# A change to a kernel

A Trainium2 kernel in raw Bass. Each change is traced through the code before it is run; then its result is given, and at the end why.

## The inputs

From the reference program:

~~~python
D_MODEL = 1024
BATCH = 1
SEQ = 2048
DEPTH = 1
DEC_BATCH = 8
DEC_SEQ = 4
PAST_LEN = 16384
PAGE_SIZE = 128
N_META = 16
D_MIX = D_MODEL
D_POOL = D_MIX // 2
D_REC = D_MIX - D_POOL
POOL_WINDOWS = (2, 4, 8, 16)
N_POOL_GROUPS = len(POOL_WINDOWS)
POOL_GROUP = D_POOL // N_POOL_GROUPS
POOL_BUF = max(POOL_WINDOWS) - 1
REC_HEAD_F = 128
N_REC_HEADS = D_REC // REC_HEAD_F
REC_HEAD_I = D_REC // N_REC_HEADS
REC_CHUNK = 64
D_FF = 2816
CONV_W = 3
D_IN = D_POOL + 4 * D_REC
EPS = 1e-6
kernel_name = 'hymba_pool_hgrn2_convffn_step'
_drawn_inputs = setup_inputs
def setup_inputs(seed: int = 0) -> dict:
    key = jax.random.key(seed)
    ks = jax.random.split(key, 21)
    nrm = lambda k, shape, s: jax.random.normal(k, shape, jnp.float32) * s
    return {
        'x_prompt': nrm(ks[0], (BATCH, SEQ, D_MODEL), 1.0),
        'x_sample': nrm(ks[1], (DEC_BATCH, DEC_SEQ, D_MODEL), 1.0),
        'state_pool': nrm(ks[2], (DEPTH, DEC_BATCH, POOL_BUF, D_POOL), 1.0),
        'state_rec': nrm(ks[3], (DEPTH, DEC_BATCH, N_REC_HEADS, REC_HEAD_F, REC_HEAD_I), 0.3),
        'state_conv': nrm(ks[4], (DEPTH, DEC_BATCH, CONV_W - 1, D_FF), 1.0),
        'meta_tokens': nrm(ks[5], (N_META, D_MODEL), 1.0),
        'norm1_g': 1.0 + nrm(ks[6], (DEPTH, D_MODEL), 0.02),
        'w_in': nrm(ks[7], (DEPTH, D_MODEL, D_IN), D_MODEL ** -0.5),
        'w_pool': nrm(ks[8], (DEPTH, N_POOL_GROUPS, POOL_GROUP, POOL_GROUP), POOL_GROUP ** -0.5),
        'pool_scale': 1.0 + nrm(ks[9], (DEPTH, D_POOL), 0.02),
        'lb_raw': nrm(ks[10], (DEPTH, D_REC), 0.1),
        'rec_norm_g': 1.0 + nrm(ks[11], (DEPTH, REC_HEAD_I), 0.02),
        'w_out': nrm(ks[12], (DEPTH, D_MIX, D_MODEL), D_MIX ** -0.5),
        'norm2_g': 1.0 + nrm(ks[13], (DEPTH, D_MODEL), 0.02),
        'w_a': nrm(ks[14], (DEPTH, D_MODEL, D_FF), D_MODEL ** -0.5),
        'w_b': nrm(ks[15], (DEPTH, D_MODEL, D_FF), D_MODEL ** -0.5),
        'conv_w': nrm(ks[16], (DEPTH, CONV_W, D_FF), CONV_W ** -0.5),
        'conv_b': nrm(ks[17], (DEPTH, D_FF), 0.01),
        'w_down': nrm(ks[18], (DEPTH, D_FF, D_MODEL), D_FF ** -0.5),
        'final_g': 1.0 + nrm(ks[19], (D_MODEL,), 0.02),
    }
def setup_inputs(seed=0):
    import zlib
    import numpy as np
    out = dict(_drawn_inputs(seed))
    spreads = {}
    factors = {'meta_tokens': 4.452,
     'pool_scale': 5.268,
     'rec_norm_g': 6.982,
     'norm2_g': 2.751,
     'conv_b': 8.0,
     'final_g': 2.843}
    for name, (base, spread) in spreads.items():
        noise = np.random.default_rng([zlib.crc32(name.encode()), seed]).standard_normal(out[name].shape)
        drawn = base * np.exp(spread * noise) if base else spread * noise
        out[name] = __import__('jax').numpy.asarray(drawn.astype(out[name].dtype))
    for name, factor in factors.items():
        out[name] = (out[name] * factor).astype(out[name].dtype)
    return out
~~~

## The kernel

This version passes the check below. Parts that the changes do not touch are left out, as marked.

~~~python
from contextlib import ExitStack, contextmanager
import numpy as np
import concourse.bass as bass
from concourse import mybir
F32 = mybir.dt.float32
F32R = mybir.dt.float32r
ALU = mybir.AluOpType
ACT = mybir.ActivationFunctionType
P = 128
D_MODEL = 1024
SEQ = 2048
DEC_BATCH = 8
DEC_SEQ = 4
N_META = 16
D_POOL = 512
POOL_BUF = 15
HEADS = 4
D_FF = 2816
EPS = 1e-6
Q_SCALE = float(P) ** -0.5
WINDOWS = (2, 4, 8, 16)
SAMPLES = DEC_BATCH * DEC_SEQ
HEAD = N_META + SAMPLES
SEQS = 1 + DEC_BATCH
BLOCK = 512
BLOCKS = SEQ // BLOCK
TILES = BLOCK // P
WIDE = HEAD + BLOCK
KD = D_MODEL // P
FT = D_FF // P
UNIT = 1024
UNITS = 96
U_F, U_Q, U_GATE, U_V, U_U, U_OUT, U_UP, U_DOWN = 0, 4, 8, 12, 16, 20, 28, 72
# ... lines 34 to 39 stand in the diff
C_HMASK = C_RESET + WIDE
C_SEQ = C_HMASK + (1 + HEAD_LEVELS) * HEAD
C_COUNT = C_SEQ + SEQS
# ... lines 43 to 70 left out
class Order:
    def __init__(self, engine, sem):
        self.engine, self.sem, self.base, self.n = engine, sem, 0, 0
# ... lines 74 to 79 left out
    def loop(self, lo, hi, marks):
        base, n = self.base, self.n
# ... lines 82 to 85 left out
        self.base, self.n = base, n + (hi - lo) * marks
def trunk_step(nc, x_prompt, x_sample, state_pool, state_rec, state_conv, meta_tokens, vectors, w_in, w_pool,
               rec_norm_g, w_out, w_a, w_b, w_down, final_g, tables,
               y_prompt, y_sample, pool_prompt, rec_prompt, conv_prompt, pool_sample, rec_sample, conv_sample):
    with ExitStack() as ctx:
        def sb(name, shape, dt=F32):
            return ctx.enter_context(nc.sbuf_tensor(name, shape, dt))
        def sem(name):
            return ctx.enter_context(nc.semaphore(name))
# ... lines 95 to 103 stand in the diff
        vec = sb("vec", [P, V_END])
        wp = sb("wp", [P, HEADS, P])
        fg = sb("fg", [P, D_MODEL])
        gn = sb("gn", [P, P])
        state = sb("state", [P, HEADS, P])
# ... lines 109 to 114 left out
        osumsq = sb("osumsq", [P, TILES + 1, HEADS])
        ovar = sb("ovar", [P, (TILES + 1) * HEADS])
        orstd = sb("orstd", [P, (TILES + 1) * HEADS])
# ... lines 118 to 124 stand in the diff
        reset = tab[:, C_RESET:C_RESET + WIDE]
        hmasks = tab[0:HEAD, C_HMASK:C_HMASK + (1 + HEAD_LEVELS) * HEAD]
        gain = [vec[:, V_N1:V_N1 + KD], vec[:, V_N2:V_N2 + KD]]
        def part(at, *shape):
            n = int(np.prod(shape))
            v = arena[:, at:at + n]
            if len(shape) == 2:
                return v.rearrange("p (a b) -> p a b", a=shape[0])
            if len(shape) == 3:
                return v.rearrange("p (a b c) -> p a b c", a=shape[0], b=shape[1])
# ... lines 135 to 141 stand in the diff
        gate = part(6720, TILES + 1, 512)
        v_tok = part(9280, TILES + 1, 512)
# ... lines 144 to 172 stand in the diff
        gelu = part(14372, 2, BLOCK)
        ha_ext = part(15396, 2, SEQS * (2 + N_META))
        hconv = part(15720, 2, SEQS * N_META)
# ... lines 176 to 181 left out
        w_hi_ready, w_ready, unit_done = sem("w_hi_ready"), sem("w_ready"), sem("unit_done")
# ... lines 183 to 194 left out
        f_taken, f_exp, f_sig, f_ln, g_ready = sem("f_taken"), sem("f_exp"), sem("f_sig"), sem("f_ln"), sem("g_ready")
        q_taken, u_taken, gate_taken, v_taken = sem("q_taken"), sem("u_taken"), sem("gate_taken"), sem("v_taken")
# ... lines 197 to 200 left out
        dec_ready, dec_exp, kd_ready, eg_ready, qe_ready, lv_ready = (
            sem("dec_ready"), sem("dec_exp"), sem("kd_ready"), sem("eg_ready"), sem("qe_ready"), sem("lv_ready"))
        a_done, a_masked, at_ready, kdt_done, kdt_ready, o_done, su_done, s_ready = (
            sem("a_done"), sem("a_masked"), sem("at_ready"), sem("kdt_done"), sem("kdt_ready"),
            sem("o_done"), sem("su_done"), sem("s_ready"))
        o_squared, o_gated = sem("o_squared"), sem("o_gated")
        hdec_ready, hdec_exp, hops_ready, ha_done, hat_ready = (
            sem("hdec_ready"), sem("hdec_exp"), sem("hops_ready"), sem("ha_done"), sem("hat_ready"))
        hkdt_done, hkdt_ready, hof_done, hof_ready, ho_done, ho_squared, ho_gated = (
            sem("hkdt_done"), sem("hkdt_ready"), sem("hof_done"), sem("hof_ready"), sem("ho_done"),
            sem("ho_squared"), sem("ho_gated"))
        v_seq_ready, hs_done, hs_ready, rec_stored = (
# ... lines 213 to 223 left out
        x2_ready, hx2_ready, out_ready, hout_ready = (
            sem("x2_ready"), sem("hx2_ready"), sem("out_ready"), sem("hout_ready"))
# ... lines 226 to 231 stand in the diff
            return (half * (TILES + 1) + tile) % 8
        @block.sync
# ... lines 234 to 251 stand in the diff
                        sp.wait_ge(y_stored[t], 16 * b)
# ... lines 253 to 265 stand in the diff
                with sp.Fori(0, FT // 2) as j:
                    for s in range(4):
                        src = (wa, wb)[s % 2]
                        unit(b, s, U_UP + 4 * j + s, raw(s, KD), src[:, :, bass.ds((2 * j + s // 2) * P, P)])
                for n in range(2):
                    cols = slice(n * 512, (n + 1) * 512)
                    with sp.Fori(0, 2) as j:
                        for s in range(4):
                            unit(b, s, U_DOWN + 12 * n + 4 * j + s, raw(s, 2),
                                 wdown[:, bass.ds(8 * j + 2 * s, 2), cols])
                    for s in range(4):
                        k, m = ((16, 2), (18, 2), (20, 1), (21, 1))[s]
                        unit(b, s, U_DOWN + 12 * n + 8 + s, raw(s, 2)[:, 0:m, :], wdown[:, k:k + m, cols])
            def store_y(b):
                for t in range(TILES):
                    sp.wait_ge(out_ready, 4 * b + t + 1)
                    sp.dma_start(y_prompt[bass.ds(b * BLOCK + P * t, P), :], x_tok[:, t, :]).then_inc(y_stored[t], 16)
            sp.dma_start(tab[:, :], tables).then_inc(tab_loaded, 16)
            sp.dma_start(junk[0:V_END, 0:P], vectors).then_inc(vec_loaded, 16)
            for t in range(TILES):
                sp.dma_start(x_tok[:, t, :], x_prompt[P * t:P * (t + 1), :]).then_inc(x_loaded[t], 16)
            sp.dma_start(x_tok[0:N_META, TILES, :], meta_tokens).then_inc(hx_loaded, 16)
            sp.dma_start(x_tok[N_META:HEAD, TILES, :], x_sample).then_inc(hx_loaded, 16)
            sp.dma_start(pool_rows[0:DEC_BATCH * POOL_BUF, :], state_pool.rearrange("n t c -> (n t) c")).then_inc(
# ... lines 290 to 299 left out
            for h in range(HEADS):
                sp.wait_ge(s_ready, BLOCKS * HEADS * TILES)
                sp.dma_start(rec_prompt[h], state[:, h, :]).then_inc(stored, 16)
            sp.wait_ge(last_taken, 1)
            sp.dma_start(pool_prompt, last_rows[0:POOL_BUF, :]).then_inc(stored, 16)
            sp.wait_ge(last_taken, 2)
            sp.dma_start(conv_prompt, conv_rows[0:2, :]).then_inc(stored, 16)
            for t in range(TILES):
                sp.wait_ge(y_stored[t], 16 * BLOCKS)
            sp.wait_ge(stored, 16 * (1 + HEADS + 2))
        @block.gpsimd
        def _(pool):
# ... lines 312 to 319 stand in the diff
                    pool.wait_ge(w_hi_ready, 4 * j + s + 1)
                    nc.gpsimd.tensor_tensor(w_lo[:, s, :], w_raw[:, s, :], w_hi[:, s, :].bitcast(F32),
                                            ALU.subtract).then_inc(w_ready, 1)
            units(0, True)
            with pool.Fori(1, BLOCKS * UNITS // 4) as j:
                units(j, False)
        @block.tensor
        def _(pe):
            def three(out, lhs, rhs, first, last):
                nc.tensor.matmul(out, lhs[0], rhs[0], start=first, stop=False)
# ... lines 330 to 367 left out
            def token_tiles(b, u0, banks, hbank, hd):
                for i in range(4):
                    pe.wait_ge(w_ready, UNITS * b + u0 + i + 1)
                    w = wslot((u0 + i) % 4, 2)
                    for kk in range(2):
                        k = 2 * i + kk
                        first, fin = k == 0, k == KD - 1
                        for t in range(TILES + hd):
                            cols = main(t) if t < TILES else slice(0, HEAD)
                            out = ps[:, banks[t], :] if t < TILES else ps[0:HEAD, hbank, :]
                            last = three(out, (h_hi[:, k, cols], h_lo[:, k, cols]),
# ... lines 379 to 436 stand in the diff
                    pe.wait_ge(hops_ready, h + 1)
# ... lines 438 to 440 left out
                    for l in range(1 + HEAD_LEVELS):
                        out = ps[0:HEAD, 0, l * HEAD:(l + 1) * HEAD]
                        if l == 0:
                            last = nc.tensor.matmul(out, k_t[:, h, 0:HEAD], q_t[:, h, 0:HEAD], start=True, stop=True)
# ... lines 445 to 458 stand in the diff
                    last = nc.tensor.matmul(ps[:, 4, 0:N_META], v_tok[0:HEAD, TILES, hc], ha_t[0:HEAD, 0:N_META],
# ... lines 460 to 463 left out
                    if h:
                        pe.wait_ge(hs_ready, h)
# ... lines 466 to 593 left out
            def down(b, hd):
                for n in range(2):
                    def ktile(i, kk, slot, wk, first, fin):
                        d = 2 * FT * b + FT * n + 2 * i + kk
                        pe.wait_ge(act_lo_ready, d + 1)
                        for t in range(TILES + hd):
                            cols = main(t) if t < TILES else slice(0, HEAD)
                            out = ps[:, bank(n, t), :] if t < TILES else ps[0:HEAD, bank(n, t), :]
                            last = three(out, (act_hi[:, kk, cols], act_lo[:, kk, cols]),
                                         [w[:, slot, wk * 512:(wk + 1) * 512] for w in (w_hi, w_lo)], first, fin)
                        return last
                    def pair(i, slot, first):
                        pe.wait_ge(w_ready, UNITS * b + U_DOWN + 12 * n + i + 1)
                        ktile(i, 0, slot, 0, first, False).then_inc(act0_used, 1)
                        ktile(i, 1, slot, 1, False, False).then_inc(unit_done, 1)
# ... lines 609 to 611 left out
                    with pe.Fori(1, 10) as i:
                        pair(i, i % 4, False)
                    for kk in range(2):
                        pe.wait_ge(w_ready, UNITS * b + U_DOWN + 12 * n + 10 + kk + 1)
                        ktile(10, kk, 2 + kk, 0, False, kk == 1).then_inc(unit_done, 1)
            pe.wait_ge(tab_loaded, 16)
            pe.wait_ge(vec_loaded, 16)
            nc.tensor.transpose(ps[:, 0, 0:V_END], junk[0:V_END, 0:P], ident[0:V_END, 0:V_END]).then_inc(setup_t, 1)
            pe.wait_ge(setup_done, 1)
# ... lines 621 to 624 left out
            pe.wait_ge(x2_ready, 8 * BLOCKS)
# ... lines 626 to 632 left out
        def _(act):
            own = Order(act, act_order)
            def squares(b, w, hd):
# ... lines 636 to 649 left out
                if hd:
# ... lines 651 to 655 left out
                    nc.scalar.activation(junk[0:HEAD, :], x_tok[0:HEAD, TILES, :], ACT.Square,
                                         accum_out=sumsq[0:HEAD, TILES:TILES + 1]).then_inc(hsquared, 1)
# ... lines 658 to 662 left out
            def norm_hi(b, w, hd):
                n = 8 * b + 4 * w
                for t in range(TILES):
                    for half in range(2):
                        act.wait_ge(t32_ready, 2 * (n + t) + half + 1)
                        nc.scalar.copy(h_hi[:, 4 * half:4 * half + 4, main(t)],
                                       t32[:, half, :].rearrange("p (k n) -> p k n", k=4)).then_inc(h_hi_ready, 1)
                if hd:
# ... lines 671 to 676 stand in the diff
                root_guess(var[:, :], rstd[:, :], var_ready, 3 * b + 1, guess_ready)
                norm_hi(b, 0, hd)
                lo = 0 if hd else HEAD
                for h in range(HEADS):
                    act.wait_ge(f_taken, 4 * b + h + 1)
                    nc.scalar.activation(f_u[:, h % 2, lo:WIDE], f_u[:, h % 2, lo:WIDE], ACT.Exp, scale=-1.0).then_inc(
                        f_exp, 1)
                    act.wait_ge(f_sig, 4 * b + h + 1)
                    nc.scalar.activation(f_u[:, h % 2, lo:WIDE], f_u[:, h % 2, lo:WIDE], ACT.Ln).then_inc(f_ln, 1)
                for h in range(HEADS):
                    act.wait_ge(unit_done, UNITS * b + U_Q + h + 1)
# ... lines 688 to 693 stand in the diff
                for t in range(TILES):
                    nc.scalar.activation(gate[:, t, :], ps[:, 4 + t, :], ACT.Silu).then_inc(gate_taken, 1)
                nc.scalar.preload_act_table_set("natural_log_exp_and_others")
                act.wait_ge(unit_done, UNITS * b + U_V + 4)
                if hd:
                    nc.scalar.copy(v_tok[0:HEAD, TILES, :], ps[0:HEAD, 4, :])
                for t in range(TILES):
                    nc.scalar.copy(v_tok[:, t, :], ps[:, t, :]).then_inc(v_taken, 1)
# ... lines 702 to 723 left out
                if hd:
# ... lines 725 to 730 left out
                    for h in range(HEADS):
# ... lines 732 to 737 left out
                        act.dma_start(s0, state_rec[:, h].rearrange("n d v -> d n v")).then_inc(rec_state_loaded, 16)
                        act.wait_ge(hdec_ready, h + 1)
                        nc.scalar.activation(h_dec[:, :, :], h_dec[:, :, :], ACT.Exp).then_inc(hdec_exp, 1)
                        act.wait_ge(hkdt_done, h + 1)
                        nc.scalar.copy(kd_tok[0:HEAD, 0, :], ps[0:HEAD, 5, 0:P]).then_inc(hkdt_ready, 1)
                        act.wait_ge(hof_done, h + 1)
                        nc.scalar.copy(o_feat, ps[:, 4, 0:HEAD]).then_inc(hof_ready, 1)
# ... lines 745 to 776 stand in the diff
                    nc.scalar.copy(h_hi[:, 4:8, main(t)], ps[:, t % 2, :].rearrange("p (k n) -> p k n", k=4)).then_inc(
# ... lines 778 to 879 left out
        def _(dve):
# ... lines 881 to 1044 left out
            def head_attention():
# ... lines 1046 to 1052 left out
                for h in range(HEADS):
# ... lines 1054 to 1064 left out
                    last = v.tensor_copy(h_dec[:, 1, :], g)
                    for l in range(HEAD_LEVELS):
# ... lines 1067 to 1074 stand in the diff
                                             HEAD if 2 ** l < DEC_SEQ else N_META)
                    last.then_inc(hops_ready, 1)
# ... lines 1077 to 1087 left out
                    gt = gate[0:HEAD, TILES, h * P:(h + 1) * P]
# ... lines 1089 to 1098 left out
            def exponents(out, g, half, size):
                o = out[:, 0:size].rearrange("p (n t) -> p n t", t=2 * half)
                gg = g[:, 0:size].rearrange("p (n t) -> p n t", t=2 * half)
                bb = gg[:, :, half - 1:half].broadcast_to([P, size // (2 * half), half])
                v.tensor_tensor(o[:, :, 0:half], bb, gg[:, :, 0:half], ALU.subtract)
                return v.tensor_tensor(o[:, :, half:2 * half], gg[:, :, half:2 * half], bb, ALU.subtract)
            def level_operand(out, e, k, q, half, size):
                def halves(t):
                    t = t[:, 0:size].rearrange("p (n t) -> p n t", t=2 * half)
                    return t[:, :, 0:half], t[:, :, half:2 * half]
# ... lines 1109 to 1178 stand in the diff
                if hd:
# ... lines 1180 to 1182 left out
                for t in (list(range(TILES)) if not hd else [TILES] + list(range(TILES))):
                    rows = slice(0, P) if t < TILES else slice(0, HEAD)
                    for h in range(HEADS):
                        gt = gate[rows, t, h * P:(h + 1) * P]
# ... lines 1187 to 1287 left out
                    v.scalar_tensor_tensor(out=x, in0=x, scalar=rstd[0:HEAD, TILES:TILES + 1], in1=fg[0:HEAD, :],
                                           op0=ALU.mult, op1=ALU.mult).then_inc(hout_ready, 1)
# ... lines 1290 to 1298 stand in the diff
                norm(b, 1, hd)
# ... lines 1300 to 1307 left out
            raw = vec[:, V_LB:V_LB + HEADS]
# ... lines 1309 to 1353 left out
~~~

## The check

Each version is built for the chip and then run in the instruction-level simulator with its race detector on. The run must end, and the outputs must be finite and agree with the reference within bounds. A version can fail by a data race, a semaphore race, a deadlock, NaN or inf, wrong values, a read of memory that it has not written, or a refusal by the build. The simulator fills memory that was never written with NaN and refuses most reads of bytes that still belong to an earlier tile. The race detector takes semaphore waits and drains, with what follows from them, as order. Queue order serves between TensorE's matmuls and transposes, except in the row-tile case below; on another engine it does not order a compute instruction's write after an earlier compute instruction's read, whatever the distance. It also counts as data races, when nothing orders them, two engines on one PSUM bank and 32-partition quadrant, reads included; two matmuls from different row tiles of one tiling mode into one bank and quadrant; and two Pool instructions in which different Q7 cores both read or both write the same 16 partitions, the cores being counted from each operand's start partition. A wait on an engine's compute instruction covers its earlier compute instructions. Most reads of SBUF or PSUM bytes last written under another tensor's name are refused, padding included.

## Change 1, to the kernel above

~~~diff
--- before.py
+++ after.py
@@ -34,6 +34,7 @@
 LEVELS = 7
 HEAD_LEVELS = 4
 EXT = POOL_BUF + N_META
+AHEAD = {TILES * (h - 1) - 1 + n: (h, (2 * n, 2 * n + 1)) for h in (2, 3) for n in range(4)}
 C_IDENT = 0
 C_MASK = C_IDENT + P
 C_RESET = C_MASK + (1 + LEVELS) * P
@@ -95,9 +96,12 @@
         h_hi = sb("h_hi", [P, KD, WIDE], F32R)
         h_lo = sb("h_lo", [P, KD, WIDE], F32R)
         x_tok = sb("x_tok", [P, TILES + 1, D_MODEL])
-        w_raw = sb("w_raw", [P, 4, UNIT])
+        with nc.sbuf_tensor("w_raw", [P, 4, UNIT], F32) as w_raw:
+            pass
+        w_lo = sb("w_lo", [P, 4, UNIT], F32R)
         w_hi = sb("w_hi", [P, 4, UNIT], F32R)
-        w_lo = sb("w_lo", [P, 4, UNIT], F32R)
+        with nc.sbuf_tensor("pooled", [P, HEADS, WIDE], F32) as pooled:
+            pass
         act_hi = sb("act_hi", [P, 2, WIDE], F32R)
         act_lo = sb("act_lo", [P, 2, WIDE], F32R)
         tab = sb("tab", [P, C_END])
@@ -118,7 +122,8 @@
         ortmp = sb("ortmp", [P, (TILES + 1) * HEADS])
         lb = sb("lb", [P, 4, HEADS])
         o_junk = sb("o_junk", [P, P])
-        arena = sb("arena", [P, 19704])
+        g_end = sb("g_end", [P, HEADS, TILES])
+        arena = sb("arena", [P, 23776])
         ps = ctx.enter_context(nc.psum_tensor("ps", [P, 8, 512], F32))
         ident = tab[:, C_IDENT:C_IDENT + P]
         masks = tab[:, C_MASK:C_MASK + (1 + LEVELS) * P]
@@ -135,7 +140,7 @@
             return v
         xn = part(12320, 2, D_MODEL)
         t32 = part(14368, 2, 512)
-        junk = part(18680, D_MODEL)
+        junk = part(22752, D_MODEL)
         q_t = part(0, HEADS, WIDE)
         k_t = part(2240, HEADS, WIDE)
         g_t = part(4480, HEADS, WIDE)
@@ -144,29 +149,29 @@
         f_u = part(11840, 2, WIDE)
         f_low = part(12960, 2, WIDE)
         f_r = part(14080, WIDE)
-        u_ext = part(11840, 2, POOL_BUF + BLOCK)
-        u_sum = part(12894, 2, POOL_BUF + BLOCK)
-        pooled = part(13948, HEADS, WIDE)
-        hu_ext = part(16188, SEQS, EXT)
-        hu_sum = part(16467, 2, SEQS * EXT)
-        pool_rows = part(17025, 512)
-        u_rows = part(17537, HEADS * SAMPLES)
-        pool_in = part(17665, HEADS * DEC_BATCH * POOL_BUF)
-        m_lv = part(11840, LEVELS, BLOCK)
-        dec = part(15424, 2, BLOCK)
-        a_all = part(16448, (1 + LEVELS) * P)
-        a_t = part(17472, 2, P)
-        kd = part(17728, WIDE)
-        qe = part(18288, WIDE)
-        kd_tok = part(18848, 2, P)
-        eg = part(19104, WIDE)
-        s0 = part(11840, DEC_BATCH, P)
-        v_seq = part(12864, SEQS, P)
-        h_lv = part(14016, HEAD_LEVELS, HEAD)
-        h_dec = part(14208, 2 + HEAD_LEVELS, HEAD)
-        ha_all = part(14496, (1 + HEAD_LEVELS) * HEAD)
-        ha_t = part(14736, HEAD)
-        o_feat = part(14784, HEAD)
+        m_lv = [part(11840, LEVELS, BLOCK), part(15424, LEVELS, BLOCK)]
+        dec = part(19008, 2, BLOCK)
+        u_sum = part(19008, 2, POOL_BUF + BLOCK)
+        u_ext = part(20062, 2, POOL_BUF + BLOCK)
+        a_all = part(20062, (1 + LEVELS) * P)
+        a_t = part(21116, 2, P)
+        kd_tok = part(21372, 2, P)
+        kd = part(21628, 2, BLOCK)
+        qe = part(22652, 2, BLOCK)
+        hu_ext = part(15424, SEQS, EXT)
+        hu_sum = part(15703, 2, SEQS * EXT)
+        pool_rows = part(16261, 512)
+        u_rows = part(16773, HEADS * SAMPLES)
+        pool_in = part(16901, HEADS * DEC_BATCH * POOL_BUF)
+        s0 = part(15424, DEC_BATCH, P)
+        v_seq = part(16448, SEQS, P)
+        h_lv = part(17600, HEAD_LEVELS, HEAD)
+        h_dec = part(17792, 2 + HEAD_LEVELS, HEAD)
+        ha_all = part(18080, (1 + HEAD_LEVELS) * HEAD)
+        ha_t = part(18320, HEAD)
+        o_feat = part(18368, HEAD)
+        h_kd = part(18416, HEAD)
+        h_qe = part(18464, HEAD)
         acts = part(0, FT, WIDE)
         a_ext = part(12320, 2, 2 + BLOCK)
         conv = part(13348, 2, BLOCK)
@@ -226,6 +231,8 @@
         y_stored = [sem(f"y_stored{t}") for t in range(TILES)]
         stored, last_t, last_taken = sem("stored"), sem("last_t"), sem("last_taken")
         block = ctx.enter_context(nc.Block())
+        def win(w):
+            return slice(w * P, (w + 1) * P)
         def main(t):
             return slice(HEAD + P * t, HEAD + P * (t + 1))
         def bank(half, tile):
@@ -234,18 +241,18 @@
         def _(sp):
             def unit(b, slot, u, dst, src):
                 if not (isinstance(b, int) and isinstance(u, int) and b == 0 and u < 4):
-                    sp.wait_ge(w_ready, b * UNITS + u - 3)
+                    sp.wait_ge(unit_done, b * UNITS + u - 3)
                 sp.dma_start(dst, src).then_inc(raw_loaded[slot], 16)
             def raw(slot, k):
                 return w_raw[:, slot, :].rearrange("p (k n) -> p k n", k=k)
-            win = w_in.rearrange("(k p) n -> p k n", p=P)
+            w_in_t = w_in.rearrange("(k p) n -> p k n", p=P)
             wout = w_out.rearrange("(k p) n -> p k n", p=P)
             wa = w_a.rearrange("(k p) n -> p k n", p=P)
             wb = w_b.rearrange("(k p) n -> p k n", p=P)
             wdown = w_down.rearrange("(k p) n -> p k n", p=P)
             def body(b):
                 for s in range(4):
-                    unit(b, s, U_F + s, raw(s, KD), win[:, :, 1024 + s * P:1024 + (s + 1) * P])
+                    unit(b, s, U_F + s, raw(s, KD), w_in_t[:, :, 1024 + s * P:1024 + (s + 1) * P])
                 if not isinstance(b, int):
                     store_y(b - 1)
                     for t in range(TILES):
@@ -253,13 +260,13 @@
                         sp.dma_start(x_tok[:, t, :], x_prompt[bass.ds(b * BLOCK + P * t, P), :]).then_inc(
                             x_loaded[t], 16)
                 for s in range(4):
-                    unit(b, s, U_Q + s, raw(s, KD), win[:, :, 512 + s * P:512 + (s + 1) * P])
+                    unit(b, s, U_Q + s, raw(s, KD), w_in_t[:, :, 512 + s * P:512 + (s + 1) * P])
                 for s in range(4):
-                    unit(b, s, U_GATE + s, raw(s, 2), win[:, 2 * s:2 * s + 2, 2048:2560])
+                    unit(b, s, U_GATE + s, raw(s, 2), w_in_t[:, 2 * s:2 * s + 2, 2048:2560])
                 for s in range(4):
-                    unit(b, s, U_V + s, raw(s, 2), win[:, 2 * s:2 * s + 2, 1536:2048])
+                    unit(b, s, U_V + s, raw(s, 2), w_in_t[:, 2 * s:2 * s + 2, 1536:2048])
                 for s in range(4):
-                    unit(b, s, U_U + s, raw(s, KD), win[:, :, s * P:(s + 1) * P])
+                    unit(b, s, U_U + s, raw(s, KD), w_in_t[:, :, s * P:(s + 1) * P])
                 for n in range(2):
                     for s in range(4):
                         unit(b, s, U_OUT + 4 * n + s, raw(s, 2), wout[:, 2 * s:2 * s + 2, n * 512:(n + 1) * 512])
@@ -312,8 +319,6 @@
             def units(j, first):
                 for s in range(4):
                     pool.wait_ge(raw_loaded[s], 16 * (j + 1))
-                    if not first:
-                        pool.wait_ge(unit_done, 4 * j + s - 3)
                     pool.sem_inc(w_slot_free, 1)
                     nc.gpsimd.tensor_scalar(w_hi[:, s, :], w_raw[:, s, :], 1.0, 1.0, ALU.mult, ALU.mult).then_inc(
                         w_hi_ready, 1)
@@ -379,58 +384,55 @@
                                          (w[0][:, kk, :], w[1][:, kk, :]), first, fin)
                     last.then_inc(unit_done, 1)
             def attention(b):
-                for h in range(HEADS):
-                    base = 16 * b + 4 * h
-                    hc = slice(h * P, (h + 1) * P)
-                    def scores(w):
-                        n = base + w
-                        if h == 0 and w == 0:
-                            pe.wait_ge(g_ready, 4 * b + HEADS)
-                        if w == 0:
-                            pe.wait_ge(lv_ready, LEVELS * (4 * b + h + 1))
-                        if not (isinstance(n, int) and n < 2):
-                            pe.wait_ge(a_masked, n - 1)
-                        c = main(w)
-                        wc = slice(w * P, (w + 1) * P)
-                        for l in range(1 + LEVELS):
-                            out = ps[:, 2 * (w % 2) + l // 4, (l % 4) * P:(l % 4 + 1) * P]
-                            if l == 0:
-                                last = nc.tensor.matmul(out, k_t[:, h, c], q_t[:, h, c], start=True, stop=True)
-                            else:
-                                last = nc.tensor.matmul(out, m_lv[:, l - 1, wc], m_lv[:, l - 1, wc],
-                                                        start=True, stop=True)
-                        last.then_inc(a_done, 1)
-                    def kd_transposed(w):
-                        n = base + w
-                        if w == 0:
-                            pe.wait_ge(kd_ready, 4 * b + h + 1)
-                            pe.wait_ge(qe_ready, 4 * b + h + 1)
-                        if not (isinstance(n, int) and n < 1):
-                            pe.wait_ge(kdt_ready, n)
-                        nc.tensor.transpose(ps[:, 5, 0:P], kd[:, main(w)], ident).then_inc(kdt_done, 1)
-                    def outputs(w):
-                        n = base + w
-                        o = ps[:, (4, 7)[w % 2], 0:P]
-                        pe.wait_ge(at_ready, n + 1)
-                        if not (isinstance(n, int) and n < 2):
-                            pe.wait_ge(o_squared, n - 1)
-                            pe.wait_ge(o_gated, n - 1)
-                        nc.tensor.matmul(o, a_t[:, w % 2, :], v_tok[:, w, hc], start=True, stop=False)
-                        if not (isinstance(n, int) and n < 1):
-                            pe.wait_ge(s_ready, n)
-                        nc.tensor.matmul(o, qe[:, main(w)], state[:, h, :], start=False, stop=True).then_inc(o_done, 1)
-                        pe.wait_ge(kdt_ready, n + 1)
-                        nc.tensor.matmul(ps[:, 6, 0:P], kd_tok[:, w % 2, :], v_tok[:, w, hc], start=True,
-                                         stop=True).then_inc(su_done, 1)
-                    scores(0)
-                    scores(1)
-                    kd_transposed(0)
-                    for w in range(TILES):
-                        if w + 1 < TILES:
-                            kd_transposed(w + 1)
-                        outputs(w)
-                        if w + 2 < TILES:
-                            scores(w + 2)
+                def scores(i):
+                    h, w, n = i // TILES, i % TILES, 16 * b + i
+                    if i == 0:
+                        pe.wait_ge(g_ready, 4 * b + HEADS)
+                    if w == 0:
+                        pe.wait_ge(lv_ready, LEVELS * (4 * b + h + 1))
+                    if not (isinstance(n, int) and n < 2):
+                        pe.wait_ge(a_masked, n - 1)
+                    c = main(w)
+                    for l in range(1 + LEVELS):
+                        out = ps[:, 2 * (i % 2) + l // 4, win(l % 4)]
+                        if l == 0:
+                            last = nc.tensor.matmul(out, k_t[:, h, c], q_t[:, h, c], start=True, stop=True)
+                        else:
+                            m = m_lv[h % 2][:, l - 1, win(w)]
+                            last = nc.tensor.matmul(out, m, m, start=True, stop=True)
+                    last.then_inc(a_done, 1)
+                def kd_transposed(i):
+                    h, w, n = i // TILES, i % TILES, 16 * b + i
+                    if w == 0:
+                        pe.wait_ge(kd_ready, 4 * b + h + 1)
+                        pe.wait_ge(qe_ready, 4 * b + h + 1)
+                    if not (isinstance(n, int) and n < 1):
+                        pe.wait_ge(kdt_ready, n)
+                    nc.tensor.transpose(ps[:, 5, 0:P], kd[:, h % 2, win(w)], ident).then_inc(kdt_done, 1)
+                def outputs(i):
+                    h, w, n = i // TILES, i % TILES, 16 * b + i
+                    hc = win(h)
+                    o = ps[:, (4, 7)[i % 2], 0:P]
+                    pe.wait_ge(at_ready, n + 1)
+                    if not (isinstance(n, int) and n < 2):
+                        pe.wait_ge(o_squared, n - 1)
+                        pe.wait_ge(o_gated, n - 1)
+                    nc.tensor.matmul(o, a_t[:, i % 2, :], v_tok[:, w, hc], start=True, stop=False)
+                    if not (isinstance(n, int) and n < 1):
+                        pe.wait_ge(s_ready, n)
+                    nc.tensor.matmul(o, qe[:, h % 2, win(w)], state[:, h, :], start=False, stop=True).then_inc(o_done, 1)
+                    pe.wait_ge(kdt_ready, n + 1)
+                    nc.tensor.matmul(ps[:, 6, 0:P], kd_tok[:, i % 2, :], v_tok[:, w, hc], start=True,
+                                     stop=True).then_inc(su_done, 1)
+                scores(0)
+                scores(1)
+                kd_transposed(0)
+                for i in range(HEADS * TILES):
+                    if i + 1 < HEADS * TILES:
+                        kd_transposed(i + 1)
+                    outputs(i)
+                    if i + 2 < HEADS * TILES:
+                        scores(i + 2)
             def head_attention():
                 for h in range(HEADS):
                     hc = slice(h * P, (h + 1) * P)
@@ -445,14 +447,14 @@
                         else:
                             last = nc.tensor.matmul(out, h_lv[:, l - 1, :], h_lv[:, l - 1, :], start=True, stop=True)
                     last.then_inc(ha_done, 1)
-                    nc.tensor.transpose(ps[0:HEAD, 5, 0:P], kd[:, 0:HEAD], ident).then_inc(hkdt_done, 1)
+                    nc.tensor.transpose(ps[0:HEAD, 5, 0:P], h_kd, ident).then_inc(hkdt_done, 1)
                     pe.wait_ge(hat_ready, h + 1)
                     pe.wait_ge(rec_state_loaded, 16 * (h + 1))
                     if h:
                         pe.wait_ge(hof_ready, h)
                     for n in range(DEC_BATCH):
                         c = N_META + n * DEC_SEQ
-                        nc.tensor.matmul(ps[:, 4, c:c + DEC_SEQ], s0[:, n, :], qe[:, c:c + DEC_SEQ], start=n == 0,
+                        nc.tensor.matmul(ps[:, 4, c:c + DEC_SEQ], s0[:, n, :], h_qe[:, c:c + DEC_SEQ], start=n == 0,
                                          stop=False, skip_group_check=True)
                     nc.tensor.matmul(ps[:, 4, N_META:HEAD], v_tok[0:HEAD, TILES, hc], ha_t[0:HEAD, N_META:HEAD],
                                      start=False, stop=True, skip_group_check=True)
@@ -671,6 +673,17 @@
                     act.wait_ge(ht32_ready, w + 1)
                     nc.scalar.copy(h_hi[:, :, 0:HEAD], t32[:, 0, 0:KD * HEAD].rearrange("p (k n) -> p k n", k=KD)
                                    ).then_inc(hh_hi_ready, 1)
+            def decays(b, h, steps):
+                for i in steps:
+                    act.wait_ge(dec_ready, 8 * (4 * b + h) + i + 1)
+                    nc.scalar.activation(dec[:, i % 2, :], dec[:, i % 2, :], ACT.Exp).then_inc(dec_exp, 1)
+                    if i == LEVELS:
+                        g = g_t[:, h, HEAD:WIDE]
+                        if not (isinstance(b, int) and h == 0):
+                            act.wait_ge(s_ready, 16 * b if h < 2 else 16 * b + 4 * (h - 1))
+                        nc.scalar.activation(g_end[:, h, :], g.rearrange("p (w t) -> p w t", t=P)[:, :, P - 1],
+                                             ACT.Exp)
+                        nc.scalar.activation(qe[:, h % 2, :], g, ACT.Exp).then_inc(eg_ready, 1)
             def body(b, hd):
                 nc.scalar.preload_act_table_set("natural_log_exp_and_others")
                 squares(b, 0, hd)
@@ -688,6 +701,10 @@
                     if hd:
                         nc.scalar.activation(q_t[:, h, 0:HEAD], ps[:, 2 + h % 2, 0:HEAD], ACT.Silu)
                     nc.scalar.activation(q_t[:, h, HEAD:WIDE], ps[:, h % 2, :], ACT.Silu).then_inc(q_taken, 1)
+                nc.scalar.preload_act_table_set("natural_log_exp_and_others")
+                for h in range(1 if hd else 2):
+                    decays(b, h, range(1 + LEVELS))
+                nc.scalar.preload_act_table(ACT.Silu)
                 act.wait_ge(unit_done, UNITS * b + U_GATE + 4)
                 if hd:
                     nc.scalar.activation(gate[0:HEAD, TILES, :], ps[0:HEAD, 2, :], ACT.Silu)
@@ -745,32 +762,27 @@
                         act.wait_ge(ho_done, h + 1)
                         if h:
                             act.wait_ge(ho_squared, h)
-                        nc.scalar.activation(junk[0:HEAD, 0:P], ps[0:HEAD, 7, 0:P], ACT.Square,
+                        nc.scalar.activation(o_junk[0:HEAD, :], ps[0:HEAD, 7, 0:P], ACT.Square,
                                              accum_out=osumsq[0:HEAD, TILES, h:h + 1]).then_inc(ho_squared, 1)
                         act.wait_ge(hs_ready, h + 1)
                         act.dma_start(rec_sample[:, h].rearrange("n d v -> d n v"), s0).then_inc(rec_stored, 16)
                     act.wait_ge(rec_stored, 16 * HEADS)
                     act.wait_ge(ho_squared, HEADS)
-                for h in range(HEADS):
-                    step = 8 * (4 * b + h)
-                    for l in range(1 + LEVELS):
-                        act.wait_ge(dec_ready, step + l + 1)
-                        nc.scalar.activation(dec[:, l % 2, :], dec[:, l % 2, :], ACT.Exp).then_inc(dec_exp, 1)
-                        if l == 0:
-                            if not (isinstance(b, int) and h == 0):
-                                act.wait_ge(s_ready, 16 * b + 4 * h)
-                            nc.scalar.activation(eg[:, HEAD:WIDE], g_t[:, h, HEAD:WIDE], ACT.Exp).then_inc(eg_ready, 1)
-                    for w in range(TILES):
-                        n = 16 * b + 4 * h + w
-                        act.wait_ge(kdt_done, n + 1)
-                        if not (isinstance(n, int) and n < 2):
-                            act.wait_ge(su_done, n - 1)
-                        nc.scalar.copy(kd_tok[:, w % 2, :], ps[:, 5, 0:P]).then_inc(kdt_ready, 1)
-                        act.wait_ge(o_done, n + 1)
-                        if not (isinstance(n, int) and n == 0):
-                            act.wait_ge(o_squared, n)
-                        nc.scalar.activation(o_junk[:, :], ps[:, (4, 7)[w % 2], 0:P], ACT.Square,
-                                             accum_out=osumsq[:, w, h:h + 1]).then_inc(o_squared, 1)
+                if hd:
+                    decays(b, 1, range(1 + LEVELS))
+                for i in range(HEADS * TILES):
+                    h, w, n = i // TILES, i % TILES, 16 * b + i
+                    act.wait_ge(kdt_done, n + 1)
+                    if not (isinstance(n, int) and n < 2):
+                        act.wait_ge(su_done, n - 1)
+                    nc.scalar.copy(kd_tok[:, i % 2, :], ps[:, 5, 0:P]).then_inc(kdt_ready, 1)
+                    act.wait_ge(o_done, n + 1)
+                    if not (isinstance(n, int) and n == 0):
+                        act.wait_ge(o_squared, n)
+                    nc.scalar.activation(o_junk[:, :], ps[:, (4, 7)[i % 2], 0:P], ACT.Square,
+                                         accum_out=osumsq[:, w, h:h + 1]).then_inc(o_squared, 1)
+                    if i in AHEAD:
+                        decays(b, *AHEAD[i])
                 root_guess(ovar[:, :], orstd[:, :], ovar_ready, b + 1, oguess_ready)
                 for t in range(TILES):
                     act.wait_ge(yt_done, 4 * b + t + 1)
@@ -1067,8 +1079,8 @@
                         last = exponents(h_dec[:, 2 + l, :], g, 2 ** l, HEAD if 2 ** l < DEC_SEQ else N_META)
                     last.then_inc(hdec_ready, 1)
                     dve.wait_ge(hdec_exp, h + 1)
-                    v.tensor_tensor(kd[:, 0:HEAD], k, h_dec[:, 0, :], ALU.mult)
-                    v.scalar_tensor_tensor(out=qe[:, 0:HEAD], in0=q, scalar=Q_SCALE, in1=h_dec[:, 1, :], op0=ALU.mult,
+                    v.tensor_tensor(h_kd, k, h_dec[:, 0, :], ALU.mult)
+                    v.scalar_tensor_tensor(out=h_qe, in0=q, scalar=Q_SCALE, in1=h_dec[:, 1, :], op0=ALU.mult,
                                            op1=ALU.mult)
                     for l in range(HEAD_LEVELS):
                         last = level_operand(h_lv[:, l, :], h_dec[:, 2 + l, :], k, q, 2 ** l,
@@ -1109,70 +1121,74 @@
                 (ol, orr), (el, er) = halves(out), halves(e)
                 v.tensor_tensor(ol, halves(k)[0], el, ALU.mult)
                 return v.tensor_tensor(orr, halves(q)[1], er, ALU.mult)
+            def exponent(b, h, i):
+                g = g_t[:, h, HEAD:WIDE]
+                if i == 1:
+                    if not (isinstance(b, int) and h == 0):
+                        dve.wait_ge(kd_ready, 4 * b + h)
+                elif not (isinstance(b, int) and h == 0 and i == 0):
+                    dve.wait_ge(lv_ready, LEVELS * (4 * b + h) + max(i - 1, 0))
+                if i == LEVELS:
+                    gw = g.rearrange("p (w t) -> p w t", t=P)
+                    v.tensor_tensor(dec[:, i % 2, :].rearrange("p (w t) -> p w t", t=P),
+                                    gw[:, :, P - 1:P].broadcast_to([P, TILES, P]), gw, ALU.subtract).then_inc(dec_ready, 1)
+                else:
+                    exponents(dec[:, i % 2, :], g, 2 ** i, BLOCK).then_inc(dec_ready, 1)
+            def operand(b, h, i):
+                q, k = q_t[:, h, HEAD:WIDE], k_t[:, h, HEAD:WIDE]
+                n = 16 * b + (0 if h < 2 else 4 * (h - 1))
+                if i in (0, LEVELS) and not (isinstance(n, int) and n == 0):
+                    dve.wait_ge(su_done if i else a_done, n)
+                dve.wait_ge(dec_exp, 8 * (4 * b + h) + i + 1)
+                if i < LEVELS:
+                    level_operand(m_lv[h % 2][:, i, :], dec[:, i % 2, :], k, q, 2 ** i, BLOCK).then_inc(lv_ready, 1)
+                    return
+                v.tensor_tensor(kd[:, h % 2, :], k, dec[:, i % 2, :], ALU.mult).then_inc(kd_ready, 1)
+                dve.wait_ge(eg_ready, 4 * b + h + 1)
+                v.scalar_tensor_tensor(out=qe[:, h % 2, :], in0=q, scalar=Q_SCALE, in1=qe[:, h % 2, :], op0=ALU.mult,
+                                       op1=ALU.mult).then_inc(qe_ready, 1)
+            def operands(b, h):
+                dve.wait_ge(q_taken, 4 * b + 4)
+                exponent(b, h, 0)
+                for i in range(1 + LEVELS):
+                    if i < LEVELS:
+                        exponent(b, h, i + 1)
+                    operand(b, h, i)
             def attention(b):
-                M = slice(HEAD, WIDE)
-                for h in range(HEADS):
-                    g, q, k = g_t[:, h, M], q_t[:, h, M], k_t[:, h, M]
-                    gw = g.rearrange("p (w t) -> p w t", t=P)
-                    step = 8 * (4 * b + h)
-                    n = 16 * b + 4 * h
-                    def exponent(l):
-                        if l < 2 and not (isinstance(b, int) and h == 0):
-                            dve.wait_ge(lv_ready, LEVELS * (4 * b + h))
-                        if l == 0:
-                            return v.tensor_tensor(dec[:, 0, :].rearrange("p (w t) -> p w t", t=P),
-                                                   gw[:, :, P - 1:P].broadcast_to([P, TILES, P]), gw,
-                                                   ALU.subtract).then_inc(dec_ready, 1)
-                        if l >= 2:
-                            if l == 2:
-                                dve.wait_ge(kd_ready, 4 * b + h + 1)
-                            else:
-                                dve.wait_ge(lv_ready, LEVELS * (4 * b + h) + l - 2)
-                        exponents(dec[:, l % 2, :], g, 2 ** (l - 1), BLOCK).then_inc(dec_ready, 1)
-                    if h == 0:
-                        dve.wait_ge(q_taken, 4 * b + 4)
-                        dve.wait_ge(v_taken, 4 * b + 4)
-                    exponent(0)
-                    exponent(1)
-                    dve.wait_ge(dec_exp, step + 1)
-                    if not (isinstance(b, int) and h == 0):
-                        dve.wait_ge(su_done, n)
-                        dve.wait_ge(a_done, n)
-                    v.tensor_tensor(kd[:, M], k, dec[:, 0, :], ALU.mult).then_inc(kd_ready, 1)
-                    for l in range(1, 1 + LEVELS):
-                        if l + 1 <= LEVELS:
-                            exponent(l + 1)
-                        if l == 2:
-                            dve.wait_ge(eg_ready, 4 * b + h + 1)
-                            v.scalar_tensor_tensor(out=qe[:, M], in0=q, scalar=Q_SCALE, in1=eg[:, M], op0=ALU.mult,
-                                                   op1=ALU.mult).then_inc(qe_ready, 1)
-                        dve.wait_ge(dec_exp, step + l + 1)
-                        level_operand(m_lv[:, l - 1, :], dec[:, l % 2, :], k, q, 2 ** (l - 1), BLOCK).then_inc(
-                            lv_ready, 1)
-                    def masked(w):
-                        dve.wait_ge(a_done, n + w + 1)
-                        if not (isinstance(n, int) and n + w == 0):
-                            dve.wait_ge(at_ready, n + w)
-                        v.tensor_tensor(a_all, ps[:, 2 * (w % 2):2 * (w % 2) + 2, :].rearrange("p a b -> p (a b)"), masks,
-                                        ALU.mult).then_inc(a_masked, 1)
-                        dve.wait_ge(a_masked, n + w + 1)
-                        if not (isinstance(n, int) and n + w < 2):
-                            dve.wait_ge(o_done, n + w - 1)
-                        v.tensor_reduce(a_t[:, w % 2, :], a_all.rearrange("p (l t) -> p t l", t=P),
-                                        mybir.AxisListType.X, ALU.add).then_inc(at_ready, 1)
-                    masked(0)
-                    for w in range(TILES):
-                        if w + 1 < TILES:
-                            masked(w + 1)
-                        dve.wait_ge(su_done, n + w + 1)
-                        if not (isinstance(n, int) and n + w == 0):
-                            dve.wait_ge(s_ready, n + w)
-                        c = HEAD + P * (w + 1) - 1
-                        v.scalar_tensor_tensor(out=state[:, h, :], in0=state[:, h, :], scalar=eg[:, c:c + 1],
-                                               in1=ps[:, 6, 0:P], op0=ALU.mult, op1=ALU.add).then_inc(s_ready, 1)
-                        gt = gate[:, w, h * P:(h + 1) * P]
-                        dve.wait_ge(o_squared, n + w + 1)
-                        v.tensor_tensor(gt, gt, ps[:, (4, 7)[w % 2], 0:P], ALU.mult).then_inc(o_gated, 1)
+                def masked(i):
+                    n = 16 * b + i
+                    dve.wait_ge(a_done, n + 1)
+                    if not (isinstance(n, int) and n == 0):
+                        dve.wait_ge(at_ready, n)
+                    v.tensor_tensor(a_all, ps[:, 2 * (i % 2):2 * (i % 2) + 2, :].rearrange("p a b -> p (a b)"), masks,
+                                    ALU.mult).then_inc(a_masked, 1)
+                    dve.wait_ge(a_masked, n + 1)
+                    if not (isinstance(n, int) and n < 2):
+                        dve.wait_ge(o_done, n - 1)
+                    v.tensor_reduce(a_t[:, i % 2, :], a_all.rearrange("p (l t) -> p t l", t=P),
+                                    mybir.AxisListType.X, ALU.add).then_inc(at_ready, 1)
+                masked(0)
+                for i in range(HEADS * TILES):
+                    h, w, n = i // TILES, i % TILES, 16 * b + i
+                    if i + 1 < HEADS * TILES:
+                        masked(i + 1)
+                    dve.wait_ge(su_done, n + 1)
+                    if not (isinstance(n, int) and n == 0):
+                        dve.wait_ge(s_ready, n)
+                    v.scalar_tensor_tensor(out=state[:, h, :], in0=state[:, h, :], scalar=g_end[:, h, w:w + 1],
+                                           in1=ps[:, 6, 0:P], op0=ALU.mult, op1=ALU.add).then_inc(s_ready, 1)
+                    gt = gate[:, w, win(h)]
+                    dve.wait_ge(o_squared, n + 1)
+                    v.tensor_tensor(gt, gt, ps[:, (4, 7)[i % 2], 0:P], ALU.mult).then_inc(o_gated, 1)
+                    if i in AHEAD:
+                        head, steps = AHEAD[i]
+                        if steps[0] == 0:
+                            exponent(b, head, 0)
+                            exponent(b, head, 1)
+                        for step in steps:
+                            operand(b, head, step)
+                            if step + 2 <= LEVELS:
+                                exponent(b, head, step + 2)
             def mixer_output(b, hd):
                 dve.wait_ge(o_squared, 16 * b + 16)
                 dve.wait_ge(o_gated, 16 * b + 16)
@@ -1290,9 +1306,15 @@
             def body(b, hd):
                 norm(b, 0, hd)
                 forget_gates(b, hd)
+                dve.wait_ge(g_ready, 4 * b + HEADS)
+                for h in range(1 if hd else 2):
+                    operands(b, h)
+                dve.wait_ge(lv_ready, LEVELS * (4 * b + (1 if hd else 2)))
                 pool_branch(b, hd)
                 if hd:
                     head_attention()
+                    dve.wait_ge(hs_ready, HEADS)
+                    operands(b, 1)
                 attention(b)
                 mixer_output(b, hd)
                 residual(b, hd)
~~~

### Trace

1. Hunks in order.
- `AHEAD`: keys 3..6 for head 2, 7..10 for head 3, two steps each.
- Allocation: `w_raw` in a `with ... pass` scope, then `w_lo`, `w_hi`; `pooled` becomes its own tensor in a closed scope, before `act_hi`, `act_lo`.
- New `g_end` [P,4,4]; `arena` 19704 to 23776.
- `junk` to 22752.
- Arena re-laid: two `m_lv`, `kd` and `qe` [2,512], new `h_kd`, `h_qe`, `eg` removed.
- Helper `win`.
- SP `unit` waits `unit_done` instead of `w_ready`; rename to `w_in_t`.
- Pool drops its `unit_done` wait.
- PE `attention` flattened over i = 0..15; score banks 0-3 and output banks 4 and 7 by i%2.
- PE head attention reads `h_kd`, `h_qe`.
- ACT `decays`, early calls, table preloads, `o_junk` for head squares, `AHEAD` calls.
- DVE `h_kd`, `h_qe`; `exponent`, `operand`, `operands`, flat `attention`; early `operands` in `body`.

2. Where does `w_lo` land? The scope of `w_raw` closes at once and frees [P,4,1024] fp32, 16384 bytes per partition. The next allocation, `w_lo`, has the same size. The replaced SP wait and the space budget only make sense if `w_lo` takes those bytes. Likewise `pooled` (4×560×4 = 8960 bytes) lies over `act_hi` and `act_lo` (4480 each).

3. Is the weight ring ordered under that aliasing? SP for unit u waits `unit_done >= 96b+u-3`, that is PE finished unit u-4, the last reader of `w_hi` and `w_lo` in that slot. u=4 waits for 1; u=95 waits for 92. Pool waits `raw_loaded[s]`, which follows that DMA, so the dropped `unit_done` wait is covered transitively for the write of `w_hi`. The earlier pool read of `w_raw` precedes `w_ready`, which PE awaits before `unit_done`. The ring is ordered.

4. Do reads match the name of the last writer? The DMA writes the slot as `w_raw`. Pool reads it as `w_raw` in `tensor_scalar`, then `tensor_tensor(w_lo[:, s, :], w_raw[:, s, :], w_hi...)` reads `w_raw` and writes `w_lo`. PE reads `w_lo`, last written as `w_lo`. The next DMA rewrites the full 1024 elements as `w_raw` for `raw(s, KD)` and `raw(s, 2)`.

5. Is every unit full? In the down section, `k, m = ((16, 2), (18, 2), (20, 1), (21, 1))[s]` and the destination is `raw(s, 2)[:, 0:m, :]`. For s = 2 and 3, m = 1: the DMA writes elements 0..511 of the slot only. In block 0, n=0, these are units 72+8+2 = 82 and 83. Pool processes `w_raw[:, s, :]` whole: `tensor_scalar(w_hi[:, s, :], w_raw[:, s, :], ...)`. Before the change elements 512..1023 held older `w_raw` data, a legal stale read. Now they were last written by pool for unit 78 as `w_lo[:, 2, :]`. The read as `w_raw` of bytes last written under `w_lo` is what the check refuses. This happens on every schedule at unit 82 of block 0, provided execution gets that far. It is a read of another tensor's data.

6. Space. Growth: arena +4072 words = 16288 bytes, `g_end` +64 bytes; saved 16384 by the alias. Net −32 bytes, so the build has room if the alias holds. Arena end: `junk` 22752+1024 = 23776; `qe` 22652+1024 = 23676. Both fit.

7. `pooled`: its writers and readers in `pool_branch` and PE are left out. It is written before it is read in the same phase, as when it lived in the arena. `act_hi`/`act_lo` of the previous block are read in `down`, which ends before the residual leading to block b's norm; the exact waits are left out.

8. `dec` slots, same-engine order on DVE. `operands(0,0)`: `exponent` i=0 writes slot 0 with no wait; i=1 slot 1; `operand` 0 waits `dec_exp` 1 and raises `lv_ready` 1; `exponent` 2 waits `lv_ready >= 0+1`, the read of slot 0. `exponent` 7 waits `lv_ready` 6, the operand 5 read of slot 1. Next head: `exponent` 0 waits `lv_ready` 7·(4b+h), covering operand 6 in slot 0; `exponent` 1 waits `kd_ready` 4b+h, covering operand 7 in slot 1. These close.

9. Counting order. Heads run 0,1,2,3 on both DVE and ACT in each block, so `dec_ready` and `dec_exp` at 8(4b+h)+i+1 match: b=1,h=2,i=7 gives 56. `lv_ready` 7 per head, `kd_ready`, `qe_ready` one per head, as PE waits; `eg_ready` one per head, as DVE waits.

10. Double-buffered `m_lv`, `kd`, `qe` for head 2 at i=3..6. `operand` 0 waits `a_done >= 16b+4`, scores 0..3 of head 0 done. `operand` 7 waits `su_done` 16b+4, after kd transposes of head 0. ACT writes `qe[:,0]` after `s_ready` 16b+4, which follows `su_done` 4 and so `outputs(3)`. Head 3 uses 16b+8 likewise. No race here.

11. Deadlock? `scores(8)` is issued after `outputs(6)` and needs `lv_ready` for head 2, finished by DVE at i=6 (operand 6), after `su_done` 7 and `o_squared` 7, both from `outputs(6)`. `kd_transposed(8)` precedes `outputs(7)` and needs operand 7, also at i=6. DVE `masked(8)` comes at i=7. ACT at i=3 runs decays 0,1 after square 3; DVE issues exponents 0,1 after `o_squared` 4. ACT at i=4 waits `kdt_done` 5 and `o_done` 5, needing `masked(4)`, issued at i=3. No cycle. Early phase: ACT decays follow `q_taken`; DVE waits `q_taken` 4b+4 and `g_ready`. PE gate units need no later ACT work shown; its bank waits are left out.

12. Arena overlaps. `u_sum` (19008) overlaps `dec`; `pool_branch` follows `dve.wait_ge(lv_ready, ...)`, which covers up to operand 6 of the last early head. Operand 7's `kd` write reads `dec[:,1]` (19520..20032) afterwards and is not covered by that wait; it raises `kd_ready`. `u_sum[0]` spans 19008..19535, `u_sum[1]` up to 20062, so DVE writes there follow that read on the same engine. The waits inside `pool_branch` are left out; a wait such as `u_taken` comes through ACT, which does not wait on `kd_ready`. Does any chain cover it? PE does not wait `kd_ready` until attention. A write-after-read race is possible and cannot be closed from the printed lines; an own-order wait in `pool_branch` would cover it.

13. `junk` (22752..23776) overlaps `qe` (22652..23676). Early `qe` writes come after `squares(b,0)`; head squares moved to `o_junk`, avoiding it. For b=0 the `qe` write follows `dec_ready`, downstream of the norm. `o_junk` at n=0 follows `act.wait_ge(ho_squared, HEADS)`. `m_lv[1]` over `s0`: `operands(0,1)` waits `hs_ready` 4, but the `rec_sample` DMA reads `s0` after `hs_ready`. Operand 0 waits `dec_exp` 9, which ACT raises after `rec_stored` 64, so it is closed. `m_lv[0]` over `f_u` and `t32` follows `g_ready`. `g_end`: its write precedes the `eg_ready` instruction, which covers it. The dropped `v_taken` wait guarded banks 0-3 and `v_tok`; PE's own waits before attention are left out.

14. Weighing. The read in step 5 is certain and rests wholly on printed lines: the half-filled down units and the whole-slot pool read. The `dec`/`u_sum` race in step 12 and the dropped `v_taken` wait would come earlier but are only possible and depend on omitted waits. The forecast is a refused read of `w_raw[:, 2, 512:1024]`, still holding `w_lo` data, at unit 82 of block 0.

Verdict before the run: it reads memory that it has not written, or goes out of bounds (chance of passing: 7 in 100).

### Result

The version read memory that it had not written, or went out of bounds.

~~~text
RuntimeError: Attempt to read data for sbuf tensor w_raw (id: 9) accessed memory that's potentially conflicting with
  - w_lo (line 93, 
~~~

## Trying a fix

Step 5 found it: `sbuf tensor w_raw` is the whole-slot Pool read and `w_lo (line 93` the earlier name on bytes 512..1023 of a half-loaded slot; the message is cut there. Tiles 20 and 21 need full loads. Step 12's likely `dec`/`u_sum` race gets a `qe_ready` wait.

~~~diff
--- before.py
+++ after.py
@@ -282,6 +282,6 @@
                                  wdown[:, bass.ds(8 * j + 2 * s, 2), cols])
                     for s in range(4):
-                        k, m = ((16, 2), (18, 2), (20, 1), (21, 1))[s]
-                        unit(b, s, U_DOWN + 12 * n + 8 + s, raw(s, 2)[:, 0:m, :], wdown[:, k:k + m, cols])
+                        k = (16, 18, 20, 20)[s]
+                        unit(b, s, U_DOWN + 12 * n + 8 + s, raw(s, 2), wdown[:, k:k + 2, cols])
             def store_y(b):
                 for t in range(TILES):
@@ -616,5 +616,5 @@
                     for kk in range(2):
                         pe.wait_ge(w_ready, UNITS * b + U_DOWN + 12 * n + 10 + kk + 1)
-                        ktile(10, kk, 2 + kk, 0, False, kk == 1).then_inc(unit_done, 1)
+                        ktile(10, kk, 2 + kk, kk, False, kk == 1).then_inc(unit_done, 1)
             pe.wait_ge(tab_loaded, 16)
             pe.wait_ge(vec_loaded, 16)
@@ -1311,4 +1311,5 @@
                     operands(b, h)
                 dve.wait_ge(lv_ready, LEVELS * (4 * b + (1 if hd else 2)))
+                dve.wait_ge(qe_ready, 4 * b + (1 if hd else 2))
                 pool_branch(b, hd)
                 if hd:
~~~

Slots 2 and 3 now both receive tiles 20 and 21, 1024 elements each, so Pool reads only fresh `w_raw` bytes. PE takes half 0 of slot 2 and half 1 of slot 3, which keeps tile 20 then 21. Unit counts and space stay the same. The `qe_ready` wait counts increments already issued on the same engine, so it cannot deadlock. A race hidden behind the refusal, resting on left-out waits, is the remaining risk. Chance of passing: 80 in 100.

The patched version passed the check.

The pass confirms that full loads with the matching half in PE remove the refused read (no chip run). The cause's "bytes 512..1023" should be elements 512..1023, bytes 2048..4095 of the slot. The `qe_ready` wait is a guess at left-out lines of `pool_branch`. Its need is unproven; it adds order and makes the `lv_ready` wait before it redundant.

## Why change 1 failed

The check's rule decides: it refuses most reads of bytes last written under another tensor's name. Before the change `w_raw` owned its bytes, so the unfilled half of a short unit held older `w_raw` data, and the same lines passed.

By the code only the checker objects: the failing version's `ktile(10, kk, 2 + kk, 0, ...)` reads columns 0..511 alone, so the stale half reaches no matmul (chip: not run). The fuller loads feed PE the same tiles 20 and 21, so that part of the patch only quiets the check.

The trace in hindsight. Step 5 decided it; units 82, 83 and 78 recount correctly. Step 4's "rewrites the full 1024 elements" does not hold for the destinations with m = 1, as step 5 corrected.

Step 6's "Net −32 bytes" recounts correctly (16288 + 64 − 16384). It counts `pooled` as free, which the second alias of step 2 gives: its 8960 bytes are those of `act_hi` and `act_lo`.

Step 2 inferred both aliases; the message confirms that of `w_raw` and `w_lo`. Steps 7, 11, 12 and 13 rested on left-out waits. The patched version orders the `dec`/`u_sum` overlap of step 12 with its own wait, so its pass does not show whether that race existed. It still lacks the dropped `v_taken` wait of step 13, and the race detector accepts that; this settles nothing for the chip.

To carry over. When a change places one SBUF tensor over another's bytes, compare the extent of every write, including short tail DMA fills such as `[:, 0:m, :]`, with the extent of each read under that name. Most whole-slot reads after a partial fill are refused where the other tensor wrote the unfilled bytes last.
